# A change to a kernel

A Trainium2 kernel in raw Bass. Each change is traced through the code before it is run; then its result is given, and at the end why.

## The inputs

From the reference program:

~~~python
D_MODEL = 1024
BATCH = 1
SEQ = 256
DEPTH = 2
HEAD_DIM = 64
ROPE_THETA = 10000.0
RET_HEADS = 4
RET_DK = 64
RET_DV = 64
RET_CHUNK = 128
SWA_Q_HEADS = 6
SWA_KV_HEADS = 2
SWA_WINDOW = 128
SWA_BLOCK = 128
MLA_HEADS = 6
MLA_Q_RANK = 384
MLA_KV_RANK = 256
MLA_NOPE = 64
MLA_ROPE = 32
MLA_V = 64
MLA_BLOCK = 128
RET_W = RET_HEADS * RET_DV
SWA_W = SWA_Q_HEADS * HEAD_DIM
MLA_W = MLA_HEADS * MLA_V
D_MIX = RET_W + SWA_W + MLA_W
IN_SIZES = (
    RET_HEADS * RET_DK,
    RET_HEADS * RET_DK,
    RET_W,
    RET_W,
    SWA_Q_HEADS * HEAD_DIM,
    SWA_KV_HEADS * HEAD_DIM,
    SWA_KV_HEADS * HEAD_DIM,
    MLA_Q_RANK,
    MLA_KV_RANK,
    MLA_ROPE,
)
IN_COLS = sum(IN_SIZES)
N_EXPERTS = 16
N_GROUPS = 4
EXPERTS_PER_GROUP = N_EXPERTS // N_GROUPS
TOP_K = 2
D_EXPERT = 256
DEEPNORM_ALPHA = (2 * DEPTH) ** 0.25
DEEPNORM_BETA = (8 * DEPTH) ** -0.25
LN_EPS = 1e-5
RMS_EPS = 1e-6
NEG_INF = -1e30
DEPTH_2 = 1
N_ATTN_HEADS = 8
ATTN_WIDTH = N_ATTN_HEADS * HEAD_DIM
def setup_inputs(seed=0):
    out = dict(first_inputs(seed))
    for name, value in second_inputs(seed + 1).items():
        if name != "x":
            out[name + "_2"] = value
    return out
def setup_inputs(seed=0):
    import zlib
    import numpy as np
    out = dict(_drawn_inputs(seed))
    spreads = {}
    factors = {'ret_gn_w': 8.0,
     'swa_sinks': 8.0,
     'mla_q_norm_w': 5.343,
     'mla_kv_norm_w': 5.265,
     'norm1_g_2': 4.31,
     'conv_b_2': 6.33,
     'b_rg_2': 38.221,
     'b_ig_2': 32.626,
     'q_norm_g_2': 8.0,
     'k_norm_g_2': 8.0,
     'norm2_g_2': 9.439}
    for name, (base, spread) in spreads.items():
        noise = np.random.default_rng([zlib.crc32(name.encode()), seed]).standard_normal(out[name].shape)
        drawn = base * np.exp(spread * noise) if base else spread * noise
        out[name] = __import__('jax').numpy.asarray(drawn.astype(out[name].dtype))
    for name, factor in factors.items():
        out[name] = (out[name] * factor).astype(out[name].dtype)
    return out
~~~

## The kernel

This version passes the check below. Parts that the changes do not touch are left out, as marked.

~~~python
from contextlib import ExitStack
import numpy as np
import concourse.bass as bass
from concourse import mybir
P = 128
SEQ, D, NL = 256, 1024, 2
T = SEQ // P
KD = D // P
HD = 64
RET_H, SWA_H, SWA_KV, MLA_H = 4, 6, 2, 6
Q_RANK, KV_RANK, NOPE, ROPE_D, MLA_VD = 384, 256, 64, 32, 64
DQ = NOPE + ROPE_D
N_EXP, N_GRP, D_EXP = 16, 4, 256
PER_GRP = N_EXP // N_GRP
# ... lines 15 to 26 left out
N_LAT = Q_RANK + KV_RANK + ROPE_D
# ... lines 28 to 76 left out
FIRST_PART, SECOND_PART = slice(0, KD // 2), slice(KD // 2, KD)
# ... lines 78 to 85 left out
LAST_STEP = {(rank, j): n for n, (_, rank, j) in enumerate(STEPS)}
# ... lines 87 to 90 left out
def split_schedule():
    front, late = {n: [] for n in range(-1, N_UNIT)}, {n: [] for n in range(-1, N_UNIT)}
    for j in range(PER_GRP):
        front[3 * j - 1], late[3 * j - 1] = [("A", 0, j)], [("B", 0, j)]
        late[3 * j + 1] = [("D", 0, j)]
    one = 3 * PER_GRP
    for n in range(one - 1, N_UNIT - 1):
        front[n] = [(kind, *STEPS[n + 1][1:]) for kind in "AB"]
        if n > one:
            late[n] = [("D", *STEPS[n - 1][1:])]
    front[N_UNIT - 1] = [("D", *STEPS[n][1:]) for n in (N_UNIT - 2, N_UNIT - 1)]
# ... lines 102 to 112 left out
BLOCK_AT = expert_blocks()
BLOCK_KIND = {b: key for key, b in BLOCK_AT.items()}
BLOCKS = sorted(BLOCK_KIND)
def blocks_used():
    order = []
    for n in range(N_UNIT + 2):
        if n < N_UNIT and LAST_STEP[STEPS[n][1:]] == n:
            order.append(BLOCK_AT["A", *STEPS[n][1:]])
        if n >= 2 and LAST_STEP[STEPS[n - 2][1:]] == n - 2 and STEPS[n - 2][2] < PER_GRP - 1:
            order.append(BLOCK_AT["D", *STEPS[n - 2][1:]])
# ... lines 123 to 125 left out
LAST_IN_WB = "D", LAST_RANK, PER_GRP - 3
def pair_turns():
    held, turns = [None] * N_PAIR, {}
    count = [0] * N_PAIR
    def last_use(b):
# ... lines 131 to 134 left out
        return (n + 2, 2) if kind == "D" else (n, "AB".index(kind))
# ... lines 136 to 156 left out
    for name, bank in jobs:
# ... lines 158 to 160 left out
def tables():
# ... lines 162 to 189 left out
    return {
# ... lines 191 to 202 left out
        "ln_eps": np.full((P, 1), LN_EPS), "rms_eps": np.full((P, 1), RMS_EPS), "one": np.ones((P, 1)), "minus_nth": np.full((P, 1), -1.0 / D),
# ... lines 204 to 209 left out
    def __init__(self, eng, sem, start=0):
        self.eng, self.sem, self.start, self.n = eng, sem, start, 0
# ... lines 212 to 217 left out
def build(nc, a, out):
    ctx = ExitStack()
    with ctx:
        def sb(name, shape):
            return ctx.enter_context(nc.sbuf_tensor(name, shape, F32))
        def sem(name):
            return ctx.enter_context(nc.semaphore(name))
# ... lines 225 to 228 left out
        def over(name, where, word, shape):
            return nc.alloc_sbuf_tensor_at(name, shape, F32R, offset=place[where] + 4 * word)
        tab = sb("tab", [P, TABLE_W])
        X = sb("X", [P, T, D])
        XT = region("XT", [P, KD, SEQ])
        LNB = sb("LNB", [P, 2, D])
        WA = region("WA", [P, 9472])
        WE = region("WE", [P, 12480])
        WB = region("WB", [P, KD * D])
        AC = region("AC", [P, 10240])
        small = sb("small", [P, 1440])
        UNIT = 2048
        W_LAT_END = KD * N_LAT
        E_SLOT = 6240
        WH = [over("WH0", "AC", 0, [P, UNIT]), over("WH1", "AC", 2 * UNIT, [P, UNIT]), over("WH2", "AC", 4 * UNIT, [P, UNIT]),
              over("WH3", "WB", 0, [P, UNIT])]
        WL = [over("WL0", "AC", UNIT, [P, UNIT]), over("WL1", "AC", 3 * UNIT, [P, UNIT]), over("WL2", "WA", W_LAT_END, [P, UNIT]),
              over("WL3", "WB", UNIT, [P, UNIT])]
        XTH = over("XTH", "WA", W_LAT_END + UNIT, [P, KD, SEQ])
        XTL = over("XTL", "WB", 3 * UNIT, [P, KD, SEQ])
        E_DN = [KD * 2 * D_EXP, E_SLOT + KD * 2 * D_EXP]
        PH = [over("PH0", "WE", E_DN[1], [P, KD, 256]), over("PH1", "WB", 2 * UNIT, [P, KD, 256]), over("PH2", "WA", 0, [P, KD, 256])]
        PL = [over("PL0", "WE", E_DN[0], [P, KD, 256]), over("PL1", "WB", UNIT, [P, KD, 256]), over("PL2", "WA", UNIT, [P, KD, 256])]
        AC_LATE = 3840
        QH = [over("QH0", "WA", 0, [P, KD, 256]), over("QH1", "WA", 2 * UNIT, [P, KD, 256]), over("QH2", "AC", AC_LATE, [P, KD, 256])]
        QL = [over("QL0", "WA", UNIT, [P, KD, 256]), over("QL1", "XT", 0, [P, KD, 256]), over("QL2", "AC", AC_LATE + UNIT, [P, KD, 256])]
        BH = [over(f"BH{p}", where, word, [P, UNIT]) for p, (where, word) in enumerate((
            ("AC", 0), ("AC", 2 * UNIT), ("WB", 0), ("WB", 2 * UNIT)))]
        BL = [over(f"BL{p}", where, word, [P, UNIT]) for p, (where, word) in enumerate((
            ("AC", UNIT), ("AC", 3 * UNIT), ("WB", UNIT), ("WB", 3 * UNIT)))]
        X1H, X1L = over("X1H", "AC", 0, [P, T, D]), over("X1L", "AC", UNIT, [P, T, D])
        SEL = over("SEL", "XT", 0, [P, T, N_SLOT * P])
        SELT = over("SELT", "WA", 4 * UNIT, [P, N_SLOT * SEQ])
        SMALL_W = P // 2
        XSA = over("XSA", "WA", 0, [P, 2, KD, 2 * P])
        XSB = over("XSB", "WA", 2 * UNIT, [P, 2, 2, KD, P])
        XSC = AC[:, 4 * UNIT:4 * UNIT + KD * SMALL_W].rearrange("p (k q) -> p k q", k=KD)
        Y = [over(f"Y{g}", "WA", g * UNIT, [P, 2, D]) for g in range(N_GRP)]
        YC = over("YC", "AC", 4 * UNIT, [P, 2, D // 2])
        HTH = [over(f"HTH{s}", "XT", s * 512, [P, 2 * P]) for s in range(2)]
        HTL = [over(f"HTL{s}", "XT", s * 512 + 256, [P, 2 * P]) for s in range(2)]
        HIDH = [over(f"HIDH{s}", "XT", s * 1024, [P, 2, SEQ]) for s in range(2)]
        HIDL = [over(f"HIDL{s}", "XT", s * 1024 + 512, [P, 2, SEQ]) for s in range(2)]
# ... lines 272 to 291 left out
        for s in range(2):
            ar = Arena(WE, s * E_SLOT)
            w_gu.append(ar.take(KD, 2 * D_EXP))
            w_dn.append(ar.take(D_EXP // P, D))
        raw = [WE[:, at:at + UNIT] for s in range(2) for at in (s * E_SLOT, s * E_SLOT + UNIT, s * E_SLOT + 2 * UNIT)]
        hsig = [XT[:, 5 + s, :] for s in range(2)]
        w_gate, w_up = ([w[:, :, n * D_EXP:(n + 1) * D_EXP] for w in w_gu] for n in range(2))
        w_out = Arena(WB).take(KD, D)
        out_raw = WE[:, 0:KD * D]
        OUT_H, OUT_L = over("OUT_H", "WB", 0, [P, KD, D]), over("OUT_L", "WE", 0, [P, KD, D])
        ATT_H, ATT_L = over("ATT_H", "XT", 0, [P, KD, SEQ]), over("ATT_L", "WE", KD * D, [P, KD, SEQ])
        ar = Arena(WA)
        mla_p1, mla_p0, mla_pT = ar.take(MLA_H, SEQ), ar.take(MLA_H, P), ar.take(MLA_H, 3 * P)
        swa_p1, swa_p0, swa_pT = ar.take(SWA_H, SEQ), ar.take(SWA_H, P), ar.take(SWA_H, 3 * P)
        ar = Arena(WB)
        lat_sq, lat_n, lat_rstd = ar.take(5, SEQ), ar.take(5, SEQ), ar.take(2, SEQ)
        w_uq = ar.take(Q_RANK // P, MLA_H, P)
        assert ar.at <= 3 * UNIT
        rope_r = Arena(WB).take(4, SEQ)
        small_hid = [XT[:, 2 * s, 0:P] for s in range(2)]
        column = WA[:, 4 * UNIT:4 * UNIT + N_SLOT * P]
        sig = [Arena(WB, 2 * UNIT + 512 * s).take(512) for s in range(2)]
# ... lines 314 to 324 left out
        assert mla_v_at >= 4 * UNIT
        ret_c, ret_sq = ar.take(T * RET_H, HD), ar.take(T * RET_H, HD)
        ar = Arena(AC)
        st_qT, st_kT, st_v = ar.take(4, SEQ), ar.take(4, SEQ), ar.take(T, 512)
        xl_pad = ar.take(4, SEQ + CONV - 1)
        conv_u, glT, rgT, igT, lruA = (ar.take(4, SEQ) for _ in range(5))
        lruT = Arena(AC, 3 * 1024).take(4, SEQ)
# ... lines 332 to 338 stand in the diff
        stS = tb("decay").rearrange("p (h c) -> p h c", h=ST_GROUP)
        w_bd = sb("w_bd", [P, 2, 4, P])
        ar = Arena(small)
        qn_g, kvn_g, gn_b, sink_b = ar.take(3), ar.take(2), ar.take(256), ar.take(SWA_H)
# ... lines 343 to 387 left out
            return psum_read[bank], n + m + 2
        def bank(name):
            return psum[(in_layer if name in in_layer else in_final)[name][0]]
        def made(name):
            return psum_full[(in_layer if name in in_layer else in_final)[name][0]], 1
# ... lines 393 to 399 stand in the diff
        raw0b_in, first_high, first_low, values_in = sem("raw0b_in"), sem("first_high"), sem("first_low"), sem("values_in")
        RAW_DMAS = (4, 2)
        unit_high, unit_low = ([sem(f"unit_{n}{s}") for s in range(3)] for n in ("high", "low"))
        norms_in, ln1_in, ln2_in = (sem(n) for n in ("norms_in", "ln1_in", "ln2_in"))
        blk_in = [sem(f"blk_in{s}") for s in range(N_RAW)]
# ... lines 405 to 430 left out
        proj_in = [sem(f"proj_in{s}") for s in range(2)]
        proj_high, proj_low = ([sem(f"proj_{n}{s}") for s in range(3)] for n in ("high", "low"))
        rms_rooted, rms_rows = sem("rms_rooted"), sem("rms_rows")
        qk_squared, qk_rstd_ok = sem("qk_squared"), sem("qk_rstd_ok")
        bd_zero, pad_zero, conv_done = sem("bd_zero"), sem("pad_zero"), sem("conv_done")
# ... lines 436 to 441 stand in the diff
        ff_used, relu_done, stored = sem("ff_used"), sem("relu_done"), sem("stored")
        def token(t):
            return slice(t * P, (t + 1) * P)
        def spread(ap, axis, shape):
# ... lines 446 to 466 left out
        def unit_parts(u):
            raw = (w_gate, w_up)[u % 2][u // 2 % 2]
            if u == 0:
                return [(SECOND_PART, slice(0, 256), raw[:, SECOND_PART, 0:256])]
            if u == 2:
                return [(slice(0, KD), slice(0, 160), raw[:, :, 0:160]), (slice(0, KD), slice(160, 176), raw[:, :, 144:160]),
                        (slice(0, KD), slice(176, 192), raw[:, :, 128:144])]
            if u in (6, 7):
                heads = w_gu[1][:, :, 0:3 * P].rearrange("p k (g m d) -> p k m g d", g=2, m=3)
                parts = [(slice(0, KD), slice(i * P, (i + 1) * P), heads[:, :, m]) for i, m in enumerate(((0, 1), (2,))[u - 6])]
                return parts + ([(slice(0, KD), slice(P, 2 * P), w_gu[1][:, :, 3 * P:4 * P])] if u == 7 else [])
            return [(slice(0, KD), slice(0, UNIT_W[u]), raw[:, :, 0:UNIT_W[u]])]
# ... lines 479 to 488 left out
        def _(sp):
            for t in range(T):
                sp.dma_start(X[:, t, :], a["x"][0, t * P:(t + 1) * P, :]).then_inc(x_in[t], 16)
            for l in range(NL):
                w = a["w_in"][bass.ds(l, 1)].rearrange("o (p k) n -> p (o k) n", k=KD)
                sp.wait_ge(raw_free, l + 1)
                for half, landed in enumerate((raw0_in, raw0b_in)):
                    part = slice(half * KD // 2, (half + 1) * KD // 2)
# ... lines 497 to 514 left out
                wo = a["w_out"][bass.ds(l, 1)].rearrange("o (c p) n -> p (o c) n", p=P)
                for u in (7, 8, 9):
                    sp.wait_ge(unit_low[u % 3], projected(l, u))
                for c in OUT_ORDER:
                    sp.dma_start(out_raw.rearrange("p (c n) -> p c n", c=KD)[:, 2 * c:2 * c + 2, :], wo[:, 2 * c:2 * c + 2, :]
                                 ).then_inc(wout_in, 16)
                def load_block(b):
# ... lines 522 to 525 left out
                    if kind == "D":
                        src = a["exp_w_down"][bass.ds(l, 1), e].rearrange("o e (c p) n -> p (o e c) n", p=P)
                        dst = raw[b % N_RAW].rearrange("p (c n) -> p c n", c=2)
                    else:
                        rows = slice(0, KD // 2) if kind == "A" else slice(KD // 2, KD)
# ... lines 531 to 550 left out
                s = proj_slot(2 * p)
                sp.dma_start(w_gu[s], w2[:, :, col:col + 512]).then_inc(proj_in[s], 16)
            wo = a["w_out_2"][0].rearrange("(c p) n -> p c n", p=P)
            sp.wait_ge(*full("gl1", NL))
# ... lines 555 to 561 stand in the diff
            def load_ff_down(c, s):
                sp.dma_start(w_dn[s], a["w_down_2"][0].rearrange("(g c p) n -> g p c n", c=2, p=P)[
                    bass.ds(c, 1)].rearrange("g p c n -> p (g c) n")).then_inc(down_in[s], 16)
            for s in range(2):
                load_up(s, s)
# ... lines 567 to 588 left out
        def _(pool):
# ... lines 590 to 592 left out
            for l in range(NL):
                def low_unit(u):
                    pool.wait_ge(unit_high[u % 3], projected(l, u))
                    for rows, cols, raw in unit_parts(u):
                        ins = nc.gpsimd.tensor_tensor(as_raw(QL[u % 3][:, rows, cols], raw), raw,
                                                      as_raw(QH[u % 3][:, rows, cols].bitcast(F32), raw), ALU.subtract)
# ... lines 599 to 624 left out
                for n, c in enumerate(OUT_ORDER):
                    pool.wait_ge(out_high, l * 4 + n + 1)
                    part = slice(2 * c, 2 * c + 2)
                    nc.gpsimd.tensor_tensor(OUT_L[:, part, :], out_raw.rearrange("p (c n) -> p c n", c=KD)[:, part, :],
                                            OUT_H[:, part, :].bitcast(F32), ALU.subtract).then_inc(out_low, 1)
# ... lines 630 to 668 left out
        def _(act):
# ... lines 670 to 688 left out
            def high_proj(u):
# ... lines 690 to 692 left out
                if u < 2:
                    act.wait_ge(*(rested, done_with)[u](BLOCK_AT["D", LAST_RANK, PER_GRP - 3], NL - 1))
# ... lines 695 to 699 left out
            def deviations(l, which):
                for t in range(T):
# ... lines 702 to 706 left out
                    nc.scalar.activation(lrs[:, t, :], lrs[:, t, :], ACT.Ln, bias=tb("ln_eps"), scale=1.0 / D).then_inc(ln_logged, 1)
# ... lines 708 to 717 left out
            for l in range(NL):
                def high_unit(u):
# ... lines 720 to 727 left out
                    for rows, cols, raw in unit_parts(u):
                        ins = nc.scalar.copy(as_raw(QH[u % 3][:, rows, cols], raw), raw)
# ... lines 730 to 752 left out
                turn = slice(NOPE, P)
# ... lines 754 to 800 left out
                def high_out(c):
                    part = slice(2 * c, 2 * c + 2)
# ... lines 803 to 835 left out
                def features_of(n):
                    act.wait_ge(*full(f"x1T{n}", l))
                    nc.scalar.copy(XT[:, 4 * (n % 2):4 * (n % 2) + 4, token(n // 2)], bank(f"x1T{n}")[:, :]).then_inc(*took(f"x1T{n}"))
# ... lines 839 to 898 left out
            def rms_rows_of(n):
                for t in range(T):
                    r, half = rss[:, t:t + 1], rss_half[:, t:t + 1]
                    if n == 0:
                        act.wait_ge(x_ready, NL * T + t + 1)
                        link(nc.scalar.activation(square_out[n], X[:, t, :], ACT.Square, scale=D ** -0.5, accum_out=r))
                        link(nc.scalar.activation(r, r, ACT.Ln, bias=tb("rms_eps")))
                    else:
                        act.wait_ge(*read(f"out{2 * t}", NL))
                        link(nc.scalar.activation(square_out[n][:, 0:512], X[:, t, 0:512], ACT.Square, scale=D ** -0.5, accum_out=half))
                        link(nc.scalar.activation(half, half, ACT.Identity, bias=tb("rms_eps")))
                        act.wait_ge(*read(f"out{2 * t + 1}", NL))
                        link(nc.scalar.activation(square_out[n][:, 0:512], X[:, t, 512:D], ACT.Square, scale=D ** -0.5, accum_out=r))
# ... lines 912 to 1002 left out
            for n in range(2):
                act.wait_ge(*full(f"att{n}", NL))
                nc.scalar.copy(XT[:, 2 * n:2 * n + 2, :], bank(f"att{n}")[:, :]).then_inc(*took(f"att{n}"))
            exp_and_ln()
# ... lines 1007 to 1013 stand in the diff
            rms_rows_of(1)
            high_features("n2T", n2g)
            def chunk_step(m, s, first=False, more_up=True, more_down=True):
                c = 2 * m + s
                if not first:
# ... lines 1019 to 1023 left out
                if more_down:
                    if not first:
                        act.wait_ge(ff_used, c)
                    high_down(3 - s, 1 - s, down_in, m + s + 1)
            chunk_step(0, 0, first=True)
# ... lines 1029 to 1035 left out
        def _(pe):
            def product(dst, pairs, first=True, last=True):
                for n, (lhsT, rhs) in enumerate(pairs):
                    ins = nc.tensor.matmul(dst, lhsT, rhs, start=first and n == 0, stop=last and n == len(pairs) - 1)
                return ins
            def features(w, cols, act_T=None):
                return [(w[:, k, cols], XT[:, k, :]) for k in range(KD)]
            def rows(w, cols, t):
                return [(XT[:, k, token(t)], w[:, k, cols]) for k in range(KD)]
            def split_features(slot, cols):
                parts = []
                for k in range(KD):
                    high, low = WH_up[slot][:, k, cols], WL_up[slot][:, k, cols]
                    parts += [(high, XTH[:, k, :]), (high, XTL[:, k, :]), (low, XTH[:, k, :])]
                return parts
            def split_product(dst, slot, cols):
                parts = split_features(slot, cols)
                for k in range(KD):
                    ins = product(dst, parts[3 * k:3 * k + 3], k == 0, k == KD - 1)
# ... lines 1055 to 1068 left out
            def split_down(slot, n, s, names, l, first, last):
                if first:
                    pe.wait_ge(*free(names[n], l))
                parts, cols = [], slice((n % 2) * 512, (n % 2 + 1) * 512)
                for c in range(2):
                    high, low = HIDH[s][:, c, token(n // 2)], HIDL[s][:, c, token(n // 2)]
                    parts += [(high, WH_dn[slot][:, c, cols]), (high, WL_dn[slot][:, c, cols]), (low, WH_dn[slot][:, c, cols])]
                ins = product(bank(names[n])[:, :], parts, first, last)
                if last:
# ... lines 1078 to 1083 left out
            def transpose_rows(prefix, src, l, ready, n_ready, spare, n_warm):
                for t in range(T):
                    keep_warm(spare, l, n_warm[t])
                    pe.wait_ge(ready, n_ready + (t + 1))
                    for n in range(4):
# ... lines 1089 to 1091 left out
                        for k in (2 * n, 2 * n + 1):
                            c = (k % 2) * SEQ + t * P
                            ins = nc.tensor.transpose(bank(name)[:, c:c + P], src[:, t, k:D:KD], ident)
# ... lines 1095 to 1133 left out
            for l in range(NL):
                transpose_rows("xT", X, l, x_ready, l * T, "lat0", (10, 6) if l else (0, 0))
                def split_tile(dst, u, c0):
                    for k in range(KD):
                        high, low = (w[u % 3][:, k, c0:c0 + P] for w in (QH, QL))
                        ins = product(dst, [(high, XTH[:, k, :]), (high, XTL[:, k, :]), (low, XTH[:, k, :])], k == 0, k == KD - 1)
                    return ins
                def split_rows(dst, u, t, w):
                    high, low = (q[u % 3][:, :, 0:w] for q in (QH, QL))
                    return product(dst, [pair for k in range(KD) for pair in (
                        (XTH[:, k, token(t)], high[:, k, :]), (XTH[:, k, token(t)], low[:, k, :]),
                        (XTL[:, k, token(t)], high[:, k, :]))])
# ... lines 1146 to 1183 left out
                product(tile_of("lat_ssq", 0), [(ones, lat_sq[:, c, :]) for c in range(3)])
                product(tile_of("lat_ssq", 1), [(ones, lat_sq[:, c, :]) for c in (3, 4)]).then_inc(*made("lat_ssq"))
# ... lines 1186 to 1201 left out
                turn = slice(NOPE, P)
# ... lines 1203 to 1208 left out
                for n in range(3):
                    pe.wait_ge(*free(f"mla_q{n}", l))
                    pe.wait_ge(*read("lat2", l))
                    for h in (2 * n, 2 * n + 1):
                        ins = product(tile_of(f"mla_q{n}", h % 2), [(w_uq[:, c, h, :], lat_n[:, c, :]) for c in range(3)])
                    ins.then_inc(*made(f"mla_q{n}"))
                for n in range(3):
                    pe.wait_ge(*free(f"mla_k{n}", l))
                    for h in (2 * n, 2 * n + 1):
                        ins = product(tile_of(f"mla_k{n}", h % 2)[0:NOPE], [
                            (w_ukv[:, c, h * P:h * P + NOPE], lat_n[:, 3 + c, :]) for c in range(2)])
                    ins.then_inc(*made(f"mla_k{n}"))
                for t in range(T):
                    pe.wait_ge(*free(f"mla_v{t}", l))
                    product(bank(f"mla_v{t}")[:, 0:384].rearrange("p (h d) -> p h d", d=MLA_VD), [
                        (lat_n[:, 3 + c, token(t)], w_ukv[:, c, :].rearrange("p (h d) -> p h d", d=P)[:, :, NOPE:P])
# ... lines 1225 to 1231 left out
                for h in range(RET_H):
                    job, part = f"ret_s{h}", slice((h % 2) * HD, (h % 2 + 1) * HD)
# ... lines 1234 to 1258 left out
                def mix_part(n, chunks, first, last, heads_low=None):
                    cols = slice((n % 2) * 512, (n % 2 + 1) * 512)
                    product(bank(f"mix{n}")[:, :], [pair for k in chunks for pair in (
                        (ATT_H[:, k, token(n // 2)], OUT_H[:, k, cols]), (ATT_H[:, k, token(n // 2)], OUT_L[:, k, cols]))], first, False)
                    if heads_low:
                        pe.wait_ge(*heads_low)
                    return product(bank(f"mix{n}")[:, :], [(ATT_L[:, k, token(n // 2)], OUT_H[:, k, cols]) for k in chunks], False, last)
# ... lines 1266 to 1293 left out
                def features_of(t):
                    pe.wait_ge(x1_ready, l * T + t + 1)
                    for n in (2 * t, 2 * t + 1):
                        job = f"x1T{n}"
                        pe.wait_ge(*free(job, l))
                        for k in range(4):
                            ins = nc.tensor.transpose(tile_of(job, k, P), X[:, t, 4 * (n % 2) + k:D:KD], ident)
                        ins.then_inc(*made(job))
                def router_part(t, half):
                    pe.wait_ge(*read(f"x1T{2 * t + half}", l))
                    return product(tile_of("router", t, N_EXP), [(XT[:, k, token(t)], router[:, k, :])
# ... lines 1305 to 1327 left out
                def gather(dst, k, cols):
                    return product(dst, [pair for t in range(T) for pair in (
                        (X1H[:, t, k * P:(k + 1) * P], SEL[:, t, cols]), (X1L[:, t, k * P:(k + 1) * P], SEL[:, t, cols]))])
                def selection_T(n, block, i):
                    return nc.tensor.transpose(tile_of(f"selT{n}", block, P), SEL[:, i % 2, (i // 2) * P:(i // 2 + 1) * P].bitcast(F32), ident)
                def slot_gates(g):
                    at = 2 * P + g * PER_GRP
                    return product(bank("selT2")[:, at:at + PER_GRP], [
# ... lines 1336 to 1338 left out
                for k in range(KD):
                    pe.wait_ge(*free(f"ga{k}", l))
                    gather(bank(f"ga{k}")[:, 0:2 * P], k, slice(0, 2 * P)).then_inc(*made(f"ga{k}"))
# ... lines 1342 to 1345 left out
                for k in range(KD):
                    pe.wait_ge(*free(f"gb{k}", l))
                    gather(bank(f"gb{k}")[:, 0:2 * P + SMALL_W], k, slice(2 * P, 4 * P + SMALL_W)).then_inc(*made(f"gb{k}"))
# ... lines 1349 to 1358 left out
                def unit_up(n):
                    slot, rank, j = STEPS[n]
                    job, last = f"gu{n % 2}", LAST_STEP[rank, j] == n
# ... lines 1362 to 1365 left out
                    for part, kind in enumerate("AB"):
# ... lines 1367 to 1373 left out
                        for k in range(KD // 2):
                            kk = 4 * part + k
                            first, end = kk == 0, kk == KD - 1
                            if slot == SMALL:
                                if n == 0:
                                    pe.wait_ge(small_gathered, l * KD + kk + 1)
                                for c in range(2):
                                    ins = nc.tensor.matmul(bank(job)[c * HD:(c + 1) * HD, 0:2 * P], XSC[:, kk, :], rows[:, k, c],
                                                           start=first, stop=end)
                            else:
                                xh, xl = (XSA[:, x, kk, slot * P:(slot + 1) * P] if slot < 2 else XSB[:, slot - 2, x, kk, :]
                                          for x in range(2))
                                ins = product(bank(job)[:, :], [(xh, high[:, k, :]), (xh, low[:, k, :]), (xl, high[:, k, :])], first, end)
                        if part == 0 and last:
# ... lines 1388 to 1395 left out
                def unit_down(n):
                    slot, rank, j = STEPS[n]
                    jobs, m = SLOT_JOBS[slot]
                    b, first, end = BLOCK_AT["D", rank, j], j == 0, j == PER_GRP - 1
                    pe.wait_ge(*(on_raw if slot == SMALL else rested)(b, l))
                    pe.wait_ge(*read("hT", l, n))
                    if first:
                        for job in jobs:
                            pe.wait_ge(*free(job, l, m))
                    if slot == SMALL:
                        rows = raw[b % N_RAW].rearrange("p (c h n) -> p c h n", c=2, h=2)
                        for c in range(2):
                            for half in range(2):
                                ins = nc.tensor.matmul(bank("sc")[half * HD:(half + 1) * HD, :], small_hid[n % 2][:, c * HD:(c + 1) * HD],
                                                       rows[:, c, half], start=first and c == 0, stop=end and c == 1)
                        if end:
                            ins.then_inc(*made("sc"))
                    else:
                        high, low = (w[pair_of(b)][:, :].rearrange("p (c n) -> p c n", c=2) for w in (BH, BL))
                        for half, job in enumerate(jobs):
                            cols, parts = slice(half * 512, (half + 1) * 512), []
                            for c in range(2):
                                hh, hl = (h[n % 2][:, c * P:(c + 1) * P] for h in (HTH, HTL))
                                parts += [(hh, high[:, c, cols]), (hh, low[:, c, cols]), (hl, high[:, c, cols])]
                            ins = product(bank(job)[:, :], parts, first, end)
# ... lines 1421 to 1424 left out
                def scatter(n, slots, first=False, last=False):
                    t, half = n // 2, n % 2
                    pairs = []
                    for g in slots:
                        to = SELT[:, g * SEQ + t * P:g * SEQ + (t + 1) * P]
                        if g == SMALL:
                            part = slice(half * HD, (half + 1) * HD)
# ... lines 1432 to 1434 left out
                    ins = product(bank(f"y{n}")[:, :], pairs, first, last)
                    if last:
# ... lines 1437 to 1451 left out
                for n in range(2):
                    pe.wait_ge(*free(f"y{n}", l))
                    scatter(n, first_slots + next_slots, first=True)
                hidden_T(N_UNIT - 1)
                unit_down(N_UNIT - 2)
                for n in range(2, 4):
                    pe.wait_ge(*free(f"y{n}", l))
                    ins = scatter(n, first_slots, first=True)
# ... lines 1460 to 1462 left out
                for n in range(2):
                    pe.wait_ge(*read(f"sa{n}", l, 2))
                    scatter(n, last_slot, last=True)
                scatter(3, next_slots)
                for n in range(2, 4):
                    scatter(n, last_slot, last=True)
# ... lines 1469 to 1475 left out
            def project(u):
# ... lines 1477 to 1482 left out
                for c in range(2):
# ... lines 1484 to 1487 left out
                    for k in range(KD):
                        high, low = (w[u % 3][:, k, c * P:(c + 1) * P] for w in (PH, PL))
                        ins = product(tile_of(job, c), [(high, XTH[:, k, :]), (high, XTL[:, k, :]), (low, XTH[:, k, :])],
# ... lines 1491 to 1508 left out
            def values(t):
                for u in (8, 9):
# ... lines 1511 to 1514 left out
                    ins = product(tile_of(job, half), [pair for k in range(KD) for pair in (
                        (XTH[:, k, token(t)], PH[u % 3][:, k, :]), (XTH[:, k, token(t)], PL[u % 3][:, k, :]),
                        (XTL[:, k, token(t)], PH[u % 3][:, k, :]))])
                    if t or u == 9:
                        ins.then_inc(*made(job))
            def z_of(h):
                job, part = f"z{h}", slice((h % 2) * HD, (h % 2 + 1) * HD)
                pe.wait_ge(*free(job, l))
                key_major_scores(bank(job), st_kT[part, h // 2, :], st_qT[part, h // 2, :]).then_inc(*made(job))
            def suffix_of(h):
                job = f"sfx{h}"
                pe.wait_ge(*free(job, l))
                pe.wait_ge(masked_sp, h + 1)
                later, s = tb("later"), stS[:, h % ST_GROUP, :]
                nc.tensor.matmul(bank(job)[:, 0:2 * P], later, s[:, 0:2 * P], start=True, stop=False)
                nc.tensor.matmul(bank(job)[:, P:2 * P], ones, s[:, 2 * P:3 * P], start=False, stop=True)
# ... lines 1531 to 1540 stand in the diff
            for n in range(4):
                head_sums(n)
            project(4)
            for name in ("q0", "q1", "k0", "k1"):
                pe.wait_ge(*read(name, l))
# ... lines 1546 to 1573 left out
            for n in range(4):
                pe.wait_ge(*free(f"out{n}", l))
                if n == 0:
                    pe.wait_ge(*read("att0", l))
                out_part(n, range(2), True, False)
# ... lines 1579 to 1588 stand in the diff
                pe.wait_ge(low_made[s], unit(m))
                pe.wait_ge(*free(f"ff{s}", l, m))
                for c in range(2):
                    ins = split_product(tile_of(f"ff{s}", c), s, slice(c * P, (c + 1) * P))
                ins.then_inc(*made(f"ff{s}"))
            def first_chunk_up():
# ... lines 1595 to 1598 left out
                split_product(tile_of("ff0", 1), 0, slice(P, 2 * P)).then_inc(*made("ff0"))
            def chunk_down(m, s, first=False, last=False):
                pe.wait_ge(low_made[2 + s], unit(m))
                pe.wait_ge(hid_ready, hidden(2 * m + s))
                for n in range(4):
                    ins = split_down(2 + s, n, s, ("m0", "m1", "m2", "m3"), l, first, last)
                if not last:
# ... lines 1606 to 1608 left out
            chunk_down(0, 0, first=True)
# ... lines 1610 to 1614 left out
            chunk_down(N_CHUNK // 2 - 1, 1, last=True)
        @block.vector
        def _(dve):
# ... lines 1618 to 1669 left out
            def softmax_maxima(name, l, link, p1, p0, scale, between=None):
# ... lines 1671 to 1678 left out
                if name == "swa":
# ... lines 1680 to 1682 left out
                    v.tensor_tensor(sk_e, sinks, mx[name], ALU.subtract)
# ... lines 1684 to 1694 left out
            def evacuate(job, dst, l, rows=slice(0, P), w=512):
                dve.wait_ge(*full(job, l))
                v.tensor_copy(dst, bank(job)[rows, 0:w]).then_inc(*took(job))
            def split_hidden(link, s):
                h = sig[s].rearrange("p (a b) -> p a b", b=SEQ)
                link(v.tensor_copy(HIDH[s][:, :, :], h))
                v.tensor_tensor(HIDL[s][:, :, :], h, HIDH[s][:, :, :].bitcast(F32), ALU.subtract).then_inc(hid_ready, 1)
            def low_up(slot, raw, n):
                dve.wait_ge(high_made[slot], n)
                v.tensor_tensor(WL_up[slot], raw, WH_up[slot].bitcast(F32), ALU.subtract).then_inc(low_made[slot], 1)
            def low_down(slot, s, n):
                dve.wait_ge(high_made[slot], n)
                v.tensor_tensor(WL_dn[slot], w_dn[s], WH_dn[slot].bitcast(F32), ALU.subtract).then_inc(low_made[slot], 1)
            def low_proj(u):
                dve.wait_ge(proj_high[u % 3], u // 3 + 1)
                v.tensor_tensor(PL[u % 3][:, :, :], raw_proj(u), PH[u % 3][:, :, :].bitcast(F32), ALU.subtract
# ... lines 1711 to 1718 left out
            for l in range(NL):
                link = Link(dve, dve_link, l * DVE_LINKS)
                def low_unit(u):
                    dve.wait_ge(unit_high[u % 3], projected(l, u))
                    for rows, cols, raw in unit_parts(u):
                        ins = v.tensor_tensor(QL[u % 3][:, rows, cols], raw, QH[u % 3][:, rows, cols].bitcast(F32), ALU.subtract)
                    ins.then_inc(unit_low[u % 3], 1)
                dve.wait_ge(first_high, l + 1)
                v.tensor_tensor(QL[0][:, FIRST_PART, 0:256], w_gate[0][:, FIRST_PART, :], QH[0][:, FIRST_PART, 0:256].bitcast(F32),
                                ALU.subtract).then_inc(first_low, 1)
                for n in range(4):
                    dve.wait_ge(xt_high, l * 4 + n + 1)
                    part = slice(2 * n, 2 * n + 2)
                    v.tensor_tensor(XTL[:, part, :], bank(f"xT{n}")[:, :].rearrange("p (a b) -> p a b", b=SEQ),
                                    XTH[:, part, :].bitcast(F32), ALU.subtract).then_inc(*took(f"xT{n}"))
# ... lines 1734 to 1736 left out
                turn = slice(NOPE, P)
# ... lines 1738 to 1771 left out
                def low_heads(n, job, part):
                    w = (part.stop - part.start) * SEQ
                    dve.wait_ge(att_high, l * 5 + n)
                    v.tensor_tensor(ATT_L[:, part, :], bank(job)[:, 0:w].rearrange("p (a b) -> p a b", b=SEQ),
                                    ATT_H[:, part, :].bitcast(F32), ALU.subtract).then_inc(*took(job))
                def low_sliding():
                    low_heads(1, "swa_o0", slice(2, 4))
                    low_heads(2, "swa_o1", slice(4, 5))
# ... lines 1780 to 1791 left out
                low_heads(3, "ret_oT", slice(0, 2))
                softmax_norm("mla", l, link, mla_p1, mla_p0)
                def low_block(*key):
                    b = BLOCK_AT[key]
                    dve.wait_ge(*rounded(b, l))
                    v.tensor_tensor(BL[pair_of(b)][:, :], raw[b % N_RAW], BH[pair_of(b)][:, :].bitcast(F32), ALU.subtract
# ... lines 1798 to 1800 left out
                low_heads(4, "mla_o0", slice(5, 7))
                low_heads(5, "mla_o1", slice(7, 8))
# ... lines 1803 to 1808 left out
                def features_of(n):
                    dve.wait_ge(*full(f"x1T{n}", l))
                    v.tensor_copy(XT[:, 4 * (n % 2):4 * (n % 2) + 4, token(n // 2)], bank(f"x1T{n}")[:, :].rearrange("p (k q) -> p k q", q=P)
# ... lines 1812 to 1814 left out
                for t in range(T):
                    dve.wait_ge(rows_high, l * T + t + 1)
                    v.tensor_tensor(X1L[:, t, :], X[:, t, :], X1H[:, t, :].bitcast(F32), ALU.subtract).then_inc(rows_low, 1)
# ... lines 1818 to 1859 left out
                for part in (slice(0, 2 * P), slice(2 * P, N_SLOT * P)):
                    for t in range(T):
                        v.tensor_scalar(SEL[:, t, part], column[:, part], token_at[:, t:t + 1], None, ALU.is_equal).then_inc(sel_made, 1)
                for k in range(KD):
                    dve.wait_ge(gathered, l * 2 * KD + k + 1)
                    v.tensor_tensor(XSA[:, 1, k, :], bank(f"ga{k}")[:, 0:2 * P], XSA[:, 0, k, :].bitcast(F32), ALU.subtract
# ... lines 1866 to 1874 left out
                for k in range(KD):
                    dve.wait_ge(gathered, l * 2 * KD + KD + k + 1)
                    v.tensor_tensor(XSB[:, :, 1, k, :], bank(f"gb{k}")[:, 0:2 * P].rearrange("p (g q) -> p g q", g=2),
                                    XSB[:, :, 0, k, :].bitcast(F32), ALU.subtract).then_inc(*took(f"gb{k}"))
# ... lines 1879 to 1892 left out
                def hidden_low(n):
# ... lines 1894 to 1896 left out
                    v.tensor_tensor(HTL[n % 2][:, :], bank("hT")[:, 0:2 * P], HTH[n % 2][:, :].bitcast(F32), ALU.subtract
                                    ).then_inc(*took("hT"))
                def slot_low(slot):
# ... lines 1900 to 1902 left out
                    for half, job in enumerate(jobs):
                        dve.wait_ge(y_high, l * (2 * N_SLOT - 1) + n + half + 1)
                        y = YC[:, :, :] if slot == SMALL else Y[slot][:, :, half * 512:(half + 1) * 512]
                        v.tensor_tensor(y[:, 1, :], bank(job)[:, :], y[:, 0, :].bitcast(F32), ALU.subtract).then_inc(*took(job))
                for n in range(N_UNIT):
                    for key in SPLIT_FRONT[n]:
                        low_block(*key)
                    if n + 1 == N_UNIT:
                        dve.wait_ge(*rested(BLOCK_AT["D", LAST_RANK, PER_GRP - 1], l))
# ... lines 1912 to 1942 left out
            def low_features(prefix, gain, which):
                for n in range(4):
                    dve.wait_ge(xt_high, (NL + which) * 4 + n + 1)
                    for k in (2 * n, 2 * n + 1):
                        ins = v.scalar_tensor_tensor(XTL[:, k, :], bank(f"{prefix}{n}")[:, (k % 2) * SEQ:(k % 2 + 1) * SEQ],
                                                     gain[:, k:k + 1], XTH[:, k, :].bitcast(F32), ALU.mult, ALU.subtract)
# ... lines 1949 to 1980 left out
            def soft_parts(h):
# ... lines 1982 to 1984 left out
                v.scalar_tensor_tensor(stW[:, h, :], z, 0.0, stW[:, h, :], ALU.min, ALU.subtract).then_inc(*took(f"z{h}"))
            def log_weights(h):
                dve.wait_ge(*read(f"z{h}", l))
                dve.wait_ge(*full(f"sfx{h}", l))
                v.tensor_tensor(stW[:, h, :], stW[:, h, :], bank(f"sfx{h}")[:, 0:3 * P], ALU.subtract
# ... lines 1990 to 2022 left out
            link(v.tensor_tensor(gel, gel, glT, ALU.mult))
            dve.wait_ge(lru_sq, 1)
            link(v.scalar_tensor_tensor(igT, igT, 0.5, lruT, ALU.mult, ALU.mult))
            for c in range(4):
# ... lines 2027 to 2032 stand in the diff
                    dve.wait_ge(*full(job, l))
                    v.tensor_tensor(part, part, bank(job)[:, :], ALU.add).then_inc(*took(job))
            dve.wait_ge(*full("att1", l))
            for s in range(2):
# ... lines 2037 to 2062 left out
INPUTS = ["x", "w_in", "ret_gn_w", "swa_sinks", "mla_q_norm_w", "mla_kv_norm_w", "mla_w_uq", "mla_w_ukv", "w_out",
# ... lines 2064 to 2066 left out
def kernel(**inputs):
# ... lines 2068 to 2073 left out
    out = nc.dram_tensor("out", (1, SEQ, D), F32, kind="ExternalOutput").ap()
# ... lines 2075 to 2077 left out
~~~

## The check

Each version is built for the chip and then run in the instruction-level simulator with its race detector on. The run must end, and the outputs must be finite and agree with the reference within bounds. A version can fail by a data race, a semaphore race, a deadlock, NaN or inf, wrong values, a read of memory that it has not written, or a refusal by the build. The simulator fills memory that was never written with NaN and refuses most reads of bytes that still belong to an earlier tile. The race detector takes semaphore waits and drains, with what follows from them, as order. Queue order serves between TensorE's matmuls and transposes, except in the row-tile case below; on another engine it does not order a compute instruction's write after an earlier compute instruction's read, whatever the distance. It also counts as data races, when nothing orders them, two engines on one PSUM bank and 32-partition quadrant, reads included; two matmuls from different row tiles of one tiling mode into one bank and quadrant; and two Pool instructions in which different Q7 cores both read or both write the same 16 partitions, the cores being counted from each operand's start partition. A wait on an engine's compute instruction covers its earlier compute instructions. Most reads of SBUF or PSUM bytes last written under another tensor's name are refused, padding included.

## Change 1, to the kernel above

~~~diff
--- before.py
+++ after.py
@@ -332,7 +332,9 @@
         xn = LNB[:, :, :]
         gel, lruH = LNB[:, 0, :].rearrange("p (a b) -> p a b", b=SEQ), LNB[:, 1, :].rearrange("p (a b) -> p a b", b=SEQ)
         qk_sq, qk_rstd = Arena(WB).take(4, 512), Arena(AC, 4 * 1024 + 4 * (SEQ + CONV - 1)).take(4, 512)
-        square_out = WB[:, 0:D], WA[:, 0:D]
+        OUT2_H, OUT2_L = over("OUT2_H", "WA", 0, [P, 4, D]), over("OUT2_L", "WB", 4 * D, [P, 4, D])
+        LRU_H, LRU_L = over("LRU_H", "WA", W_LAT_END + UNIT, [P, 4, SEQ]), over("LRU_L", "WA", W_LAT_END + UNIT + 4 * SEQ, [P, 4, SEQ])
+        square_out = WB[:, 0:D], WA[:, 4 * D:5 * D]
         ln_square = WA[:, 0:D], AC[:, 0:D]
         centred = [WA[:, (1 + t) * D:(2 + t) * D] for t in range(T)], [XT[:, 4 * t:4 * t + 4, :].rearrange("p k n -> p (k n)") for t in range(T)]
         stW = Arena(WA, 2 * UNIT).take(ST_H, 3 * P)
@@ -393,7 +395,7 @@
         def took(name):
             return psum_read[(in_layer if name in in_layer else in_final)[name][0]], 1
         ident_in, tab_in, router_in, final_in, bd_in = (sem(n) for n in ("ident_in", "tab_in", "router_in", "final_in", "bd_in"))
-        wout2_in = sem("wout2_in")
+        wout2_in, wout3_in = sem("wout2_in"), sem("wout3_in")
         x_in = [sem(f"x_in{t}") for t in range(T)]
         wup_in, wuq_in, wout_in = sem("wup_in"), sem("wuq_in"), sem("wout_in")
         raw0_in, raw_in = sem("raw0_in"), [sem(f"raw_in{s}") for s in range(2)]
@@ -436,6 +438,7 @@
         consts2 = sem("consts2")
         log1pd, soft, masked_sp = sem("log1pd"), sem("soft"), sem("masked_sp")
         wexp, w_masked = sem("wexp"), sem("w_masked")
+        out2_high, out2_low, lru_high, lru_low = sem("out2_high"), sem("out2_low"), sem("lru_high"), sem("lru_low")
         lru_la, lru_at, lru_m2, lru_sq, gel_in, gel_t, lru_mix, sp_lam = (
             sem(n) for n in ("lru_la", "lru_at", "lru_m2", "lru_sq", "gel_in", "gel_t", "lru_mix", "sp_lam"))
         up_in, down_in = [sem(f"up_in{s}") for s in range(2)], [sem(f"down_in{s}") for s in range(2)]
@@ -555,7 +558,7 @@
             sp.dma_start(w_out[:, 0:4, :], wo[:, 0:4, :]).then_inc(wout_in, 16)
             sp.dma_start(w_out[:, 4:6, :], wo[:, 4:6, :]).then_inc(wout2_in, 16)
             sp.wait_ge(*full("v1_rest", NL))
-            sp.dma_start(w_out[:, 6:KD, :], wo[:, 6:KD, :]).then_inc(wout2_in, 16)
+            sp.dma_start(w_out[:, 6:KD, :], wo[:, 6:KD, :]).then_inc(wout3_in, 16)
             def load_up(c, s):
                 sp.dma_start(w_gu[s][:, :, 0:FF_CHUNK], a["w_up_2"][0].rearrange("(p k) n -> p k n", k=KD)[
                     :, :, bass.ds(c * FF_CHUNK, FF_CHUNK)]).then_inc(up_in[s], 16)
@@ -1007,7 +1010,13 @@
             def high_chunk(s, n):
                 act.wait_ge(up_in[s], n * 16)
                 high_up(s, w_gate[s])
+            def high_out2(c):
+                act.wait_ge((wout2_in, wout3_in)[c], 16)
+                nc.scalar.copy(OUT2_H[:, 2 * c:2 * c + 2, :], w_out[:, 4 + 2 * c:6 + 2 * c, :]).then_inc(out2_high, 1)
+            high_out2(0)
             act.wait_ge(lru_mix, 1)
+            nc.scalar.copy(LRU_H[:, :, :], lruH).then_inc(lru_high, 1)
+            high_out2(1)
             high_down(2, 0, down_in, 1)
             high_chunk(0, 1)
             high_chunk(1, 1)
@@ -1531,10 +1540,18 @@
                 nc.tensor.matmul(bank(job)[:, 2 * P:3 * P], later, s[:, 2 * P:3 * P], start=True, stop=True
                                  ).then_inc(*made(job))
             def out_part(n, chunks, first, last):
-                ins = product(bank(f"out{n}")[:, :], [
-                    ((XT if k < 4 else lruH)[:, k % 4, token(n // 2)], w_out[:, k, (n % 2) * 512:(n % 2 + 1) * 512])
-                    for k in chunks], first, last)
-                if last:
+                product(bank(f"out{n}")[:, :], [(XT[:, k, token(n // 2)], w_out[:, k, (n % 2) * 512:(n % 2 + 1) * 512])
+                                                for k in chunks], first, last)
+            def out_recurrent(n, c):
+                cols, dst = slice((n % 2) * 512, (n % 2 + 1) * 512), bank(f"out{n}")[:, :]
+                chunks = range(2 * c, 2 * c + 2)
+                pe.wait_ge(out2_high, c + 1)
+                product(dst, [(LRU_H[:, k, token(n // 2)], OUT2_H[:, k, cols]) for k in chunks], False, False)
+                pe.wait_ge(out2_low, c + 1)
+                product(dst, [(LRU_H[:, k, token(n // 2)], OUT2_L[:, k, cols]) for k in chunks], False, False)
+                pe.wait_ge(lru_low, 1)
+                ins = product(dst, [(LRU_L[:, k, token(n // 2)], OUT2_H[:, k, cols]) for k in chunks], False, c == 1)
+                if c == 1:
                     ins.then_inc(*made(f"out{n}"))
             for u in range(4):
                 project(u)
@@ -1579,10 +1596,13 @@
                 if n == 0:
                     pe.wait_ge(*read("att1", l))
                 out_part(n, range(2, 4), False, False)
-            pe.wait_ge(wout2_in, 2 * 16)
-            pe.wait_ge(lru_mix, 1)
-            for n in range(4):
-                out_part(n, range(4, KD), False, True)
+            pe.wait_ge(lru_high, 1)
+            for c in range(2):
+                for n in range(2):
+                    out_recurrent(n, c)
+            for n in range(2, 4):
+                for c in range(2):
+                    out_recurrent(n, c)
             transpose_rows("n2T", xn, l, rms_rows, T, "ff0", (0, 8))
             keep_warm("ff0", l, 2)
             def chunk_up(m, s):
@@ -2027,6 +2047,14 @@
                 ins = v.tensor_tensor_scan(lruH[:, c, :], lruA[:, c, :], igT[:, c, :], 0.0, ALU.mult, ALU.add)
             link(ins)
             v.tensor_tensor(lruH, lruH, gel, ALU.mult).then_inc(lru_mix, 1)
+            def low_out2(c):
+                dve.wait_ge(out2_high, c + 1)
+                v.tensor_tensor(OUT2_L[:, 2 * c:2 * c + 2, :], w_out[:, 4 + 2 * c:6 + 2 * c, :],
+                                OUT2_H[:, 2 * c:2 * c + 2, :].bitcast(F32), ALU.subtract).then_inc(out2_low, 1)
+            low_out2(0)
+            dve.wait_ge(lru_high, 1)
+            v.tensor_tensor(LRU_L[:, :, :], lruH, LRU_H[:, :, :].bitcast(F32), ALU.subtract).then_inc(lru_low, 1)
+            low_out2(1)
             def add_rows(prefix, tiles=range(4)):
                 for n in tiles:
                     job, part = f"{prefix}{n}", X[:, n // 2, (n % 2) * 512:(n % 2 + 1) * 512]
~~~

### Trace

**Step 1. The diff, hunk by hunk.**
- Hunk 1: adds `OUT2_H` (WA), `OUT2_L` (WB), `LRU_H` and `LRU_L` (WA); moves `square_out[1]` from `WA[:, 0:D]` to `WA[:, 4 * D:5 * D]`.
- Hunk 2: adds semaphore `wout3_in`.
- Hunk 3: adds `out2_high`, `out2_low`, `lru_high`, `lru_low`.
- Hunk 4: the DMA of `w_out[:, 6:KD, :]` now increments `wout3_in`.
- Hunk 5: ACT rounds two halves of `w_out[:, 4:8]` and `lruH`.
- Hunk 6: `out_part` now reads only XT; `out_recurrent` adds three products per chunk pair into banks `out0..out3`.
- Hunk 7: PE drops the waits on `wout2_in` 32 and `lru_mix`; new loop order.
- Hunk 8: DVE makes the low parts.

**Step 2. Word ranges.** `W_LAT_END` = 8·672 = 5376.
- `OUT2_H`: WA 0..4096.
- `LRU_H`: 7424, length 4·256 = 1024, ends 8448.
- `LRU_L`: 8448..9472, exactly the end of WA (9472).
- `OUT2_L`: WB 4096..8192, the end of WB (8·1024).
- `square_out[1]`: WA 4096..5120.

The overlays take no new SBUF. Older tenants: `PH2` WA 0..2048, `PL2` 2048..4096, `stW` from 4096 (8 heads of 384 reach 7168), `WL2` 5376..7424, `XTH` 7424..9472, `XTL` WB 6144..8192. `w_out[:, 4:8]` is WB 4096..8192, the same words as `OUT2_L`.

**Step 3. Does `OUT2_L` destroy weights still to be read?** Chunk c writes rows 2c, 2c+1 at WB 4096 + 2048c. Its source `w_out[:, 4 + 2 * c:6 + 2 * c, :]` starts at the same word, so each element is overwritten by the instruction that reads it, address for address. For c=0 the range is 4096..6144, for c=1 it is 6144..8192; neither touches the other's source. The other reader is ACT's copy, and `dve.wait_ge(out2_high, c + 1)` puts it first. PE no longer reads `w_out` rows 4 to 7: `out_part` is called with `range(2)` and `range(2, 4)` only. An fp32 two-source op does not enter a 2-port mode (the Trainium skill's "VectorE: DVE Perf Modes"), so the in-place walk is a single ascending one. Names: both reads are as WB, which the DMA wrote; PE reads `OUT2_L` under the name DVE wrote.

**Step 4. Can ACT write `OUT2_H` while PE still reads `PH2`/`PL2`?** `high_out2(0)` waits only for `wout2_in` 16, and that DMA follows `gl1`, before `values` reads `PH[8 % 3]`. But earlier on ACT stands `act.wait_ge(*full(f"att{n}", NL))` for n = 0, 1. The attention sums need all of v, so those matmuls depend on both `values(t)`; a wait on a PE instruction covers its earlier ones. DVE's reads of `PH2` for the low part precede PE's use through the low-part semaphore. The write lands after all of them.

**Step 5. `LRU_H` and `LRU_L` over `XTH`.** Readers of `XTH` in the final layer before these writes are PE (`project`, `values`) and DVE (`low_features`). PE's reads end by `v1_rest`: the SP line that lets row 6 of `w_out` land on `XTL` waits for exactly that. ACT's `att` waits come later still. DVE's own reads reach it back through `took`, PE, `att`, ACT and `lru_high`, so its write of `LRU_L` does not lean on queue order. ACT's own former writes of `XTH` are covered by the same loop.

**Step 6. Is `lruH` complete and still there?** DVE writes it with `.then_inc(lru_mix, 1)`; ACT waits 1, copies, increments `lru_high`. DVE's subtraction follows `dve.wait_ge(lru_high, 1)`, which also orders it after its own multiply. `lruH` is `LNB[:, 1]`, which `xn` takes for t=1. Any overwrite there needs the t=1 statistics, after `read("out3")`; out3 needs `lru_low`, so both readers have ended.

**Step 7. Semaphore values and cycles.** `wout2_in` and `wout3_in` get one DMA each, wait 16: no partial counts mix, as the Trainium skill's "DMA: Bandwidth & Descriptors" asks for in-flight transfers. `out2_high`: ACT only, 1 then 2. `out2_low`: DVE only, 1 then 2. `lru_high`, `lru_low`: one increment each.
- ACT: high0, wait `lru_mix`, `lru_high`, high1, then `high_down`.
- DVE: `lru_mix`, wait high 1, low0, wait `lru_high`, `lru_low`, wait high 2, low1.
- PE: wait `lru_high`, then (n=0,c=0) high 1, low 1, `lru_low`; (0,1) wants high 2, low 2.

Every wait points to an item earlier in another list that does not depend on PE's out products. DVE's `full("att1")` after this block is issued by PE earlier. No cycle appears.

**Step 8. Accumulation.** n=0: `out_part(range(2), True)` opens the bank, `range(2, 4)` continues, `out_recurrent(0, 0)` issues three products with start and stop false, `(0, 1)` ends with stop at `c == 1` and increments `made("out0")` once. Then n=1; n=2 and 3 run c=0, 1 in turn. Each bank gets one increment, and DVE's `add_rows` waits on it. Four groups are open in four job banks, no second start in any. k indexes 0..3 in both `LRU_H` and `OUT2_H`, matching features 4..7. Terms are high·high, high·low, low·high; the missing low·low is negligible. Both operands of each matmul are F32R tensors of 128 partitions, 512 columns: one bank.

**Step 9. The moved `square_out[1]`.** ACT writes t=0 squares after `read("out0")`, while PE may still read `OUT2_H` for n=2 and 3. At the old place that would clash with `OUT2_H` words 0..1024; at 4096..5120 it meets only dead `stW`, whose readers ended with the `att` products. `WL2` begins at 5376. Clear.

**Step 10. What later overwrites the new tensors.** `XTH` for n2T is written by ACT after `full("n2T…")`, and PE transposes after every out product, so reads of `LRU_H`/`LRU_L` are over. `XTL` follows `xt_high`. `sig` at WB 4096..5120 is filled from `ff` products, later again. The early `high_down(2, …)` and `high_chunk` presumably use slots `WH2`, `WH0`, `WH1` in AC, and low slot 2 is WA 5376..7424, which stops where `LRU_H` begins. The lines defining `WH_up` and `WH_dn` are left out, as are the Pool's final-layer lines.

**Step 11. Operands.** ACT copies are SBUF to SBUF, `[P, 2, D]` and `[P, 4, SEQ]` on both sides. DVE subtractions match shape, start at partition 0, and read the rounded part through `bitcast(F32)`. Five more semaphores are added; the total is not printed.

**Step 12. Weighing.** No fault was found. The riskiest access is ACT's `OUT2_H` write over `PH2`/`PL2`, closed by `act.wait_ge(*full(f"att{n}", NL))`; next is the in-place `OUT2_L`, closed by `dve.wait_ge(out2_high, c + 1)`. The forecast is that the version should pass, with residual doubt in the unseen slots and Pool lines.

Verdict before the run: it passes the check (chance of passing: 86 in 100).

### Result

The version passed the check.

## Why change 1 passed

A near version failed with a semaphore race:

~~~text
SemaphoreRace: Activation (I-2184) waits for semaphore $121 wout2_in >= 16, which can be met by SP (I-946) (incremented it to 16) and also by SP (I-948) (incremented it to 32): on hardware the wait may pass after either.
~~~

From that version to this one:

~~~diff
--- before.py
+++ after.py
@@ -396,5 +396,5 @@
             return psum_read[(in_layer if name in in_layer else in_final)[name][0]], 1
         ident_in, tab_in, router_in, final_in, bd_in = (sem(n) for n in ("ident_in", "tab_in", "router_in", "final_in", "bd_in"))
-        wout2_in = sem("wout2_in")
+        wout2_in, wout3_in = sem("wout2_in"), sem("wout3_in")
         x_in = [sem(f"x_in{t}") for t in range(T)]
         wup_in, wuq_in, wout_in = sem("wup_in"), sem("wuq_in"), sem("wout_in")
@@ -559,5 +559,5 @@
             sp.dma_start(w_out[:, 4:6, :], wo[:, 4:6, :]).then_inc(wout2_in, 16)
             sp.wait_ge(*full("v1_rest", NL))
-            sp.dma_start(w_out[:, 6:KD, :], wo[:, 6:KD, :]).then_inc(wout2_in, 16)
+            sp.dma_start(w_out[:, 6:KD, :], wo[:, 6:KD, :]).then_inc(wout3_in, 16)
             def load_up(c, s):
                 sp.dma_start(w_gu[s][:, :, 0:FF_CHUNK], a["w_up_2"][0].rearrange("(p k) n -> p k n", k=KD)[
@@ -1012,5 +1012,5 @@
                 high_up(s, w_gate[s])
             def high_out2(c):
-                act.wait_ge(wout2_in, (c + 1) * 16)
+                act.wait_ge((wout2_in, wout3_in)[c], 16)
                 nc.scalar.copy(OUT2_H[:, 2 * c:2 * c + 2, :], w_out[:, 4 + 2 * c:6 + 2 * c, :]).then_inc(out2_high, 1)
             high_out2(0)
~~~

The easiest place to break was the first wait on the two weight transfers. ACT now needs rows 4 to 5 of `w_out` before rows 6 to 7, so `high_out2(0)` must know that one particular DMA has landed.

The old PE code waited for `wout2_in` at `2 * 16`. Only both increments together reach that sum, so one shared semaphore was enough. In the near version both DMAs still increment `wout2_in`, while ACT waits at `(c + 1) * 16`, that is 16 first. The message names that wait (I-2184) and two SP instructions, I-946 and I-948, either of which can meet it. SP's `sp.wait_ge(*full("v1_rest", NL))` between the two DMAs waits for a PE result; it does not wait for the first DMA to land.

The passing version gives the second DMA `wout3_in` and waits `(wout2_in, wout3_in)[c], 16`: one increment per semaphore, one meaning per wait. The need for this here, where nothing orders the second increment after the first or after the wait, comes from the message. The DMA page of the Trainium skill supports it for the chip: with a shared semaphore, increments of a later DMA can fill the count before the earlier one has landed. On a chip the near version could therefore round stale weights (not run).

Another new risk, `OUT2_L` written over `w_out`, is ordered by `dve.wait_ge(out2_high, c + 1)`.

The trace in hindsight. Step 7 decided it: "one DMA each, wait 16: no partial counts mix" is the very difference from the near version.

Step 8 is false in order: "Then n=1; n=2 and 3 run". For n of 0 and 1 the loop takes c outermost: (0,0), (1,0), (0,1), (1,1). Each bank still gets one closing increment. Its last line is false in width as well: only the moving operand has 512 columns, while the stationary slice `[:, k, token(n // 2)]` of `LRU_H` or `LRU_L` has 128. Step 7 likewise goes from (0,0) to (0,1), leaving out (1,0).

Step 9 is false in extent: "`OUT2_H` words 0..1024". The printed writes for n=1 use `[:, 0:512]`, so the old place would have touched words 0 to 512.

Steps 4, 5, 6 and 10 lean on left-out attention, `xn`, slot and Pool lines. The pass settles those doubts for the simulator.

To carry over. When a single wait for the sum of two DMAs on one semaphore is split into a wait per DMA, check that each DMA has its own semaphore or that the second DMA's increment is ordered after the wait for the first, or after the first DMA's increment.
